# A change to a kernel

A Trainium2 kernel in Tile. Each change is traced through the code before it is run; then its result is given, and at the end why.

## The inputs

From the reference program:

~~~python
D_MODEL = 2048
BATCH = 1
SEQ = 256
DEPTH = 1
DEC_BATCH = 8
DEC_SEQ = 8
PAST_LEN = 2048
PAGE_SIZE = 128
D_A = D_MODEL // 2
CHUNK = 128
SGU_GROUPS = 8
SGU_HEAD = D_A // SGU_GROUPS
D_B = D_MODEL // 2
CONV_WIDTH = 31
N_MEM = 256
N_MEM_HEADS = 4
D_C = D_MODEL // 2
MEM_HEAD_DIM = D_C // N_MEM_HEADS
N_BRANCH = 3
D_FF = 4 * D_MODEL
N_IN = 2 * D_A + 2 * D_B + D_C + N_BRANCH * D_MODEL
SPLITS = [D_A, 2 * D_A, 2 * D_A + D_B, 2 * D_A + 2 * D_B, 2 * D_A + 2 * D_B + D_C]
EPS = 1e-6
kernel_name = "gated_parallel_sgu_conformer_memattn_decoder_step"
_first_inputs = setup_inputs
_narrow_inputs = setup_inputs
~~~

The reference program's inputs, by name, type and shape:

~~~text
x_prompt: float32 [1, 256, 2048]
x_sample: float32 [8, 8, 2048]
mem_prompt: float32 [1, 256, 2048]
cache_mem_k: float32 [1, 8, 256, 4, 256]
cache_mem_v: float32 [1, 8, 256, 4, 256]
state_conv: float32 [1, 8, 30, 1024]
attn_norm_g: float32 [1, 2048]
w_in: float32 [1, 2048, 11264]
b_gate: float32 [1, 6144]
sgu_ln_g: float32 [1, 1024]
sgu_ln_b: float32 [1, 1024]
sgu_w: float32 [1, 8, 128, 128]
sgu_b: float32 [1, 8, 128]
w_a_out: float32 [1, 1024, 2048]
conv_w: float32 [1, 31, 1024]
conv_b: float32 [1, 1024]
conv_ln_g: float32 [1, 1024]
conv_ln_b: float32 [1, 1024]
w_b_out: float32 [1, 1024, 2048]
mem_norm_g: float32 [1, 2048]
w_mem_kv: float32 [1, 2048, 2048]
w_c_out: float32 [1, 1024, 2048]
w_o: float32 [1, 2048, 2048]
mlp_norm_g: float32 [1, 2048]
w_up: float32 [1, 2048, 8192]
w_down: float32 [1, 8192, 2048]
final_norm_g: float32 [2048]
~~~

## The kernel

This version passes the check below. Parts that the changes do not touch are left out, as marked.

~~~python
from collections import defaultdict
from contextlib import ExitStack
import concourse.bass as bass
import concourse.tile as tile
from concourse import mybir
from concourse.masks import make_identity
from concourse._compat import with_exitstack
F32 = mybir.dt.float32
F32R = mybir.dt.float32r
AF = mybir.ActivationFunctionType
ALU = mybir.AluOpType
AX = mybir.AxisListType
D = 2048
NP, NS, NT = 256, 64, 320
DEPTH_LOAD = 4
RAW_BUFS = 3
DEPTH_SPLIT = 2
EPS = 1e-6
CONV_PACE = 0.75
WARM = 5
class PacedVector:
    HALF = ("tensor_scalar", "tensor_copy")
    def __init__(self, engine):
        self.engine = engine
        self.spent = 0.0
    def __getattr__(self, name):
        fn = getattr(self.engine, name)
        def call(*args, **kw):
            out = kw["out"] if "out" in kw else args[0]
            n = out.size() // out.partition_size()
            self.spent += 0.08 + n * (0.0006 if name in self.HALF else 0.00105)
            return fn(*args, **kw)
        return call
@with_exitstack
def decoder_step_kernel(
    ctx: ExitStack,
    tc: tile.TileContext,
    x_prompt, x_sample, mem_prompt, cache_k, cache_v, state_conv,
    attn_g, w_in, b_gate, sgu_ln_g, sgu_ln_b, sgu_w, sgu_b, w_a_out,
    conv_w, conv_b, conv_ln_g, conv_ln_b, w_b_out, mem_g, w_kv,
    w_c_out, w_o, mlp_g, w_up, w_down, final_g,
    y_prompt, y_sample, out_k, out_v, out_hist_p, out_hist_s, out_chunk_v,
):
    nc = tc.nc
    V = PacedVector(nc.vector)
    pool = ctx.enter_context(tc.tile_pool(name="sb", bufs=1))
    psum = ctx.enter_context(tc.tile_pool(name="ps", bufs=1, space=bass.MemoryType.PSUM))
    counter = [0]
    def sb(shape, tag, dt=F32, bufs=1, name=None):
        counter[0] += 1
        return pool.tile(shape, dt, tag=tag, name=f"{name or tag}_{counter[0]}", bufs=bufs)
    def ps_main(shape):
        counter[0] += 1
        return psum.tile(shape, F32, tag="main", name=f"acc_{counter[0]}", bufs=6)
    def ps_misc(shape):
        counter[0] += 1
        return psum.tile(shape, F32, tag="misc", name=f"misc_{counter[0]}", bufs=2)
    def tmp():
        return sb([128, NT], "tr", bufs=3)
    def f32(ap):
        return ap.bitcast(F32)
    def split(hi, lo, src):
        nc.scalar.activation(hi, src, AF.Copy)
        V.tensor_tensor(out=lo, in0=src, in1=f32(hi), op=ALU.subtract)
    def split_scaled(hi, lo, src, g):
        nc.scalar.activation(hi, src, AF.Copy, scale=g)
        V.scalar_tensor_tensor(
            out=lo, in0=src, scalar=g, in1=f32(hi), op0=ALU.mult, op1=ALU.subtract
        )
    delayed = []
    clock = [0]
    def after(n, fn):
        delayed.append((clock[0] + n, fn))
    def run_delayed():
        clock[0] += 1
        due = [d for d in delayed if d[0] <= clock[0]]
        for d in due:
            delayed.remove(d)
            d[1]()
    def newton(r, v, t):
        V.tensor_tensor(out=t, in0=r, in1=r, op=ALU.mult)
        V.tensor_tensor(out=t, in0=t, in1=v, op=ALU.mult)
        V.tensor_scalar(t, t, -0.5, 1.5, op0=ALU.mult, op1=ALU.add)
        V.tensor_tensor(out=r, in0=r, in1=t, op=ALU.mult)
    def flush():
        while delayed:
            delayed.pop(0)[1]()
    def rstd_chain(v, r, t, sums, scale, then=None, gap=1, between=()):
        V.tensor_scalar(v, sums, scale, EPS, op0=ALU.mult, op1=ALU.add)
        def root():
            nc.scalar.activation(r, v, AF.Sqrt)
        def invert():
            V.reciprocal(r, r)
        def refine():
            newton(r, v, t())
            if then:
                then()
        for k, fn in enumerate((root, invert, refine)):
            if gap:
                after((k + 1) * gap, fn)
            else:
                fn()
                for other in between[k:k + 1]:
                    other()
    def rstd_row(v, sums, scale):
        r = sb([128, NT], "rstd")
        rstd_chain(v, r, tmp, sums, scale)
        return r
    def rstd_col(sums, scale, n=1, then=None, gap=1, between=()):
        c = sb([128, 3, 4], "rs", bufs=2)
        v, t, r = c[:, 0, :n], c[:, 1, :n], c[:, 2, :n]
        rstd_chain(v, r, lambda: t, sums, scale, then, gap, between)
        return r
    groups = []
    def add_group(src, k0, nk, n0, kind, key):
        groups.append(dict(src=src, k0=k0, nk=nk, n0=n0, kind=kind, key=key))
    win = w_in[0]
    for n in range(2):
        add_group(win, 0, 16, 3072 + 512 * n, "T", ("glu_b", n))
        add_group(win, 0, 16, 2048 + 512 * n, "T", ("glu_a", n))
    for n in range(2):
        add_group(win, 0, 16, 4096 + 512 * n, "T", ("q", n))
    for n in range(4):
        add_group(w_kv[0], 0, 16, 512 * n, "N", ("kv", n))
    for n in range(4):
        add_group(win, 0, 16, 9216 + 512 * n, "T", ("gC", n))
    for n in range(2):
        add_group(win, 0, 16, 512 * n, "T", ("u", n))
    for n in range(2):
        add_group(win, 0, 16, 1024 + 512 * n, "T", ("v", n))
    for n in range(4):
        add_group(w_c_out[0], 0, 8, 512 * n, "T", ("wC", n))
    for n in range(4):
        add_group(win, 0, 16, 5120 + 512 * n, "T", ("gA", n))
        add_group(w_a_out[0], 0, 8, 512 * n, "T", ("wA", n))
    for n in range(4):
        add_group(win, 0, 16, 7168 + 512 * n, "T", ("gB", n))
        add_group(w_b_out[0], 0, 8, 512 * n, "T", ("wB", n))
    for n in range(4):
        add_group(w_o[0], 0, 16, 512 * n, "T", ("wo", n))
    for f in range(4):
        for n in range(4):
            add_group(w_up[0], 0, 16, 2048 * f + 512 * n, "T", ("up", 4 * f + n))
        for n in range(4):
            add_group(w_down[0], 16 * f, 16, 512 * n, "T", ("down", 4 * f + n))
    halves = []
    first = {}
    for g in groups:
        first[g["key"]] = len(halves)
        for h in range(g["nk"] // 2):
            halves.append((g, h))
    NH = len(halves)
# ... lines 153 to 155 left out
    def pieces(j):
        return (slice(0, 1), slice(1, 2)) if j == 0 else (slice(0, 2),)
    def load_to(i):
        while issued[0] <= min(i, NH - 1):
            j = issued[0]
            g, h = halves[j]
            t = sb([128, 2, 512], "wraw", bufs=RAW_BUFS, name="wraw")
            r0 = (g["k0"] + 2 * h) * 128
            src = g["src"][r0:r0 + 256, g["n0"]:g["n0"] + 512].rearrange("(k p) n -> p k n", p=128)
            for ks in pieces(j):
                nc.sync.dma_start(t[:, ks], src[:, ks])
            raws[j] = t
            issued[0] += 1
    def columns(j, k):
        raw, tiles = parts[j][1][:, k], [p[:, k] for p in parts[j][::2]]
        if halves[j][0]["key"][0] == "q":
            raw = raw.rearrange("p (i j) -> p j i", j=2)
            tiles = [p.rearrange("p (j i) -> p j i", j=2) for p in tiles]
        return [raw] + tiles
    def split_part(j, k):
        g, h = halves[j]
        t, hi = columns(j, k)[:2]
        nc.scalar.activation(hi, t, AF.Copy, scale=col("attn_g", 2 * h + k))
    def residue_part(j, k):
        g, h = halves[j]
        t, hi, lo = columns(j, k)
        V.scalar_tensor_tensor(
            out=lo, in0=t, scalar=col("attn_g", 2 * h + k), in1=f32(hi),
            op0=ALU.mult, op1=ALU.subtract,
        )
    def split_alloc(j):
        hi = sb([128, 2, 512], "whi", F32R, bufs=3, name="whi")
        parts[j] = [hi, raws.pop(j)]
    def residue_alloc(j):
        parts[j].append(sb([128, 2, 512], "wlo", F32R, bufs=3, name="wlo"))
    def split_to(i):
        while issued[1] <= min(i, NH - 1):
            j = issued[1]
            issued[1] += 1
            split_alloc(j)
            if halves[j][0]["src"] is win:
                for k in range(2):
                    split_part(j, k)
            else:
                nc.scalar.activation(parts[j][0], parts[j][1], AF.Copy)
    def residue_to(i):
        while issued[2] <= min(i, NH - 1):
            j = issued[2]
            issued[2] += 1
            residue_alloc(j)
            if halves[j][0]["src"] is win:
                for k in range(2):
                    residue_part(j, k)
            else:
                hi, t, lo = parts[j]
                V.tensor_tensor(out=lo, in0=t, in1=f32(hi), op=ALU.subtract)
    side = defaultdict(list)
    def spread(lo, hi, steps):
        slots = [i for i in range(lo, hi) if not ends[i]] or [lo]
        for s, fn in enumerate(steps):
            side[slots[s * len(slots) // len(steps)]].append(fn)
    def later(at, fn):
        side[at].append(fn)
    S = {}
    def prologue():
        rest = sb([104, 128], "tr", bufs=3, name="vrows")
        S["rest"] = rest
        ag = sb([16, 128], "tr", bufs=3, name="agrows")
        nc.sync.dma_start(ag, attn_g[0].rearrange("(r c) -> r c", c=128))
        xn = sb([128, 2, D], "T1", name="xn")
        xs = sb([64, D], "T2", name="xs")
        xp_v = x_prompt[0].rearrange("(t p) d -> p t d", p=128)
        xs_v = x_sample.rearrange("b s d -> (b s) d")
        def x_load(c0, w):
            cs = slice(c0, c0 + w)
            nc.sync.dma_start(xn[:, :, cs], xp_v[:, :, cs])
            nc.sync.dma_start(xs[:, cs], xs_v[:, cs])
        S["x_load"] = x_load
        for j, (c0, w) in enumerate(((0, 256), (256, 256), (512, 512))):
# ... lines 235 to 249 left out
        S["col"] = {"attn_g": 104}
        for name, src, n in (
            ("mlp_g", mlp_g, 16), ("mem_g", mem_g, 16), ("b_gate", b_gate, 48),
            ("conv_b", conv_b, 8), ("conv_ln_g", conv_ln_g, 8), ("conv_ln_b", conv_ln_b, 8),
        ):
            nc.gpsimd.dma_start(rest[r0:r0 + n, :], src[0].rearrange("(r c) -> r c", c=128))
            S["col"][name] = r0
            r0 += n
# ... lines 258 to 274 left out
    def x_in_step(m):
        pt = ps_misc([128, 512])
        for a, p, c0 in S["toks"]:
            nc.tensor.transpose(
                pt[:, c0:c0 + p], a[:, 128 * m:128 * (m + 1)], S["ident"][:p, :p]
            )
        split(S["hh"][:, m], S["hl"][:, m], pt[:, :NT])
    def early_steps():
        ident = S["ident"]
        ss = {}
        def vec_step():
            vp = ps_misc([128, 512])
            nc.tensor.transpose(vp[:, :104], S["rest"], ident[:104, :104])
            nc.scalar.activation(S["vecs"][:, :104], vp[:, :104], AF.Copy)
            mask = sb([128, 4], "rowmask")
            V.tensor_reduce(
                mask, ident.rearrange("p (h b s) -> p b h s", h=4, b=4), axis=AX.XY, op=ALU.add
            )
            S["mask"] = mask
        def sq_step(c, i):
            a, p, c0 = S["toks"][i]
            d = sb([128, 512], "at", bufs=3)
            nc.scalar.activation(
                d[:p], a[:, 512 * c:512 * (c + 1)], AF.Square, accum_out=S["xss"][:p, i, c:c + 1]
            )
        def rstd_step():
            tot = sb([128, 3], "xst3")
            V.tensor_reduce(tot, S["xss"], axis=AX.X, op=ALU.add)
            ss["r"] = rstd_col(tot, 1.0 / D, 3, spread_step)
        def spread_step():
            for i, (a, p, c0) in enumerate(S["toks"]):
                b = ss[i] = sb([128, 128], "at", bufs=3)
                V.tensor_copy(b[:p], ss["r"][:p, i:i + 1].to_broadcast([p, 128]))
        def row_step():
            pr = ps_misc([128, 512])
            for i, (a, p, c0) in enumerate(S["toks"]):
                nc.tensor.matmul(pr[:, c0:c0 + p], ss[i][:p], ident[:p, :p], start=True, stop=True)
            S["rstd1"] = sb([128, NT], "rstd1")
            nc.scalar.activation(S["rstd1"], pr[:, :NT], AF.Copy)
# ... lines 314 to 317 left out
    def col(name, i):
        c = S["col"][name] + i
        return S["vecs"][:, c:c + 1]
    def conv_setup():
# ... lines 322 to 327 left out
        for g in range(2):
            nc.sync.dma_start(
                hist[:, g], state_conv[0, 4 * g:4 * g + 4].rearrange("b t c -> (b t) c")
            )
        nc.sync.dma_start(cwn, conv_w[0])
        nc.sync.dma_start(out_hist_s[0, :, 0:14, :], state_conv[0, :, 8:22, :])
        for t in cx:
            nc.gpsimd.memset(t[:, :, 0:30], 0.0)
        cw = sb([128, 8, 31], "cw")
        S["cw"] = cw
        steps = []
        def cw_step():
            p = ps_misc([128, 8, 64])
            for ct in range(8):
                nc.tensor.transpose(
                    p[:, ct, :31], cwn[:, 128 * ct:128 * (ct + 1)], ident[:31, :31]
                )
            nc.scalar.activation(cw, p[:, :, :31], AF.Copy)
        steps.append(cw_step)
        def hist_step(ct):
            p = ps_misc([128, 2, 256])
            for g in range(2):
                nc.tensor.transpose(
                    p[:, g, :120], hist[:, g, 128 * ct:128 * (ct + 1)], ident[:120, :120]
                )
            dst = cx[ct // 4][:, ct % 4, 286:590].rearrange("p (b w) -> p b w", w=38)
            for g in range(2):
                nc.scalar.activation(
                    dst[:, 4 * g:4 * g + 4, 0:30],
                    p[:, g, :120].rearrange("p (b t) -> p b t", t=30), AF.Copy,
                )
# ... lines 359 to 361 left out
    def cx_of(ct):
        return S["cx"][ct // 4][:, ct % 4]
    def conv_step(ct, w):
# ... lines 365 to 368 left out
        wc = S["cw"][:, ct, w:w + 1]
        for out, src in ((o, c[:, w:w + NP]), (os_, cs[:, :, w:w + 8])):
            if w == 0:
                V.tensor_scalar(out, src, wc, col("conv_b", ct), op0=ALU.mult, op1=ALU.add)
            else:
                V.scalar_tensor_tensor(
                    out=out, in0=src, scalar=wc, in1=out, op0=ALU.mult, op1=ALU.add
                )
    def conv_state_steps():
        ident = S["ident"]
        steps = []
        def prompt(g):
            p = ps_misc([128, 4, 128])
            for i in range(4):
                nc.tensor.transpose(p[:, i], cx_of(4 * g + i)[:, 158:286], ident)
            t = sb([128, 512], "at", bufs=3)
            nc.scalar.activation(t, p.rearrange("p a b -> p (a b)"), AF.Copy)
            nc.gpsimd.dma_start(out_hist_p[0, 0, :, 512 * g:512 * (g + 1)], t[98:128, :])
        def sample(g):
            p = ps_misc([128, 4, 128])
            d = sb([128, 4, 128], "at", bufs=3)
            for i in range(4):
                c = cx_of(4 * g + i)[:, 286:590].rearrange("p (b w) -> p b w", w=38)
# ... lines 392 to 394 left out
            for i in range(4):
                nc.tensor.transpose(p[:, i], d[:, i], ident)
            t = sb([128, 512], "at", bufs=3)
            nc.scalar.activation(t, p.rearrange("p a b -> p (a b)"), AF.Copy)
            for b in range(8):
# ... lines 400 to 406 left out
    def conv_ln_steps():
        dc = S["dc"]
        steps = []
        st = {}
        def sum_step(c0, c1):
            if c0 == 1:
                st["acc"] = sb([128, NT], "lnacc", name="lnacc")
                V.tensor_tensor(out=st["acc"], in0=dc[:, 0], in1=dc[:, 1], op=ALU.add)
                c0 = 2
            for c in range(c0, c1):
                V.tensor_tensor(out=st["acc"], in0=st["acc"], in1=dc[:, c], op=ALU.add)
        steps.append(lambda: sum_step(1, 4))
        steps.append(lambda: sum_step(4, 8))
        def mean_step():
            st["m"] = ps_misc([128, 512])
            nc.tensor.matmul(st["m"][:, :NT], S["ones"], st["acc"], start=True, stop=True)
            for c in range(4):
                V.tensor_tensor(out=dc[:, c], in0=dc[:, c], in1=st["m"][:, :NT], op=ALU.subtract)
        def mean2_step():
            for c in range(4, 8):
                V.tensor_tensor(out=dc[:, c], in0=dc[:, c], in1=st["m"][:, :NT], op=ALU.subtract)
        steps += [mean_step, mean2_step]
        def sq_step(c0, c1):
            for c in range(c0, c1):
                if c == 0:
                    nc.scalar.activation(st["acc"], dc[:, 0], AF.Square)
                else:
                    t = tmp()
                    nc.scalar.activation(t, dc[:, c], AF.Square)
                    V.tensor_tensor(out=st["acc"], in0=st["acc"], in1=t, op=ALU.add)
        for c in range(0, 8, 2):
            steps.append(lambda c=c: sq_step(c, c + 2))
        def var_step():
            v = ps_misc([128, 512])
            nc.tensor.matmul(v[:, :NT], S["ones"], st["acc"], start=True, stop=True)
            st["r"] = rstd_row(st["acc"], v[:, :NT], 1.0)
        steps.append(var_step)
        return steps, st
    def silu_step(c, st):
        if c == 0:
            flush()
        z, sg = S["dc"][:, c], tmp()
        g, b = col("conv_ln_g", c), col("conv_ln_b", c)
        V.tensor_tensor(out=z, in0=z, in1=st["r"], op=ALU.mult)
        after(1, lambda: nc.scalar.activation(sg, z, AF.Sigmoid, bias=b, scale=g))
        def scale():
            V.tensor_scalar(z, z, g, b, op0=ALU.mult, op1=ALU.add)
            V.tensor_tensor(out=z, in0=z, in1=sg, op=ALU.mult)
        after(2, scale)
    def yb_step(c):
        if c == 0:
            S["yb"] = [sb([128, 8, NT], t, F32R, name="yb") for t in ("T4a", "T4b")]
        split(S["yb"][0][:, c], S["yb"][1][:, c], S["dc"][:, c])
# ... lines 460 to 472 left out
        steps = []
        def tr_step(g0):
            p = ps_misc([128, 4, 128])
            for i in range(4):
                nc.tensor.transpose(p[:, i], wn[:, g0 + i], ident)
            nc.scalar.activation(wT[:, g0:g0 + 4], p, AF.Copy)
        steps += [lambda: tr_step(0), lambda: tr_step(4)]
        def bd_step():
            for b in range(8):
                nc.gpsimd.dma_start(
                    bd[64 + 8 * b:72 + 8 * b, :, 8 * b:8 * b + 8], wT[0:8, :, 0:8]
                )
            lngb = sb([128, 2, 1024], "T5", name="lngb")
            nc.gpsimd.dma_start(lngb[:, 0], sgu_ln_g[0].partition_broadcast(128))
            nc.gpsimd.dma_start(lngb[:, 1], sgu_ln_b[0].partition_broadcast(128))
            S["lngb"] = lngb
        steps.append(bd_step)
        return steps
    def vnat_alloc():
        v01 = sb([128, 2, 1024], "T7", name="vnat01")
        v2b = sb([128, 2, 1024], "T4a", name="vnat2")
        S["vnat"] = (v01[:, 0], v01[:, 1], v2b[:, 0])
        S["sgub"] = v2b[:, 1].rearrange("p (g t) -> p g t", g=8)
        nc.gpsimd.dma_start(
            v2b[:, 1], sgu_b[0].rearrange("g t -> (g t)").partition_broadcast(128)
        )
    TOKW = (0, 128, 192)
    def v_tr_step(n, tt, tiles):
        p = ps_misc([128, 4, 128])
        for i in range(4):
            nc.tensor.transpose(p[:, i], tiles[i][:, TOKW[tt]:TOKW[tt] + 128], S["ident"])
        nc.scalar.activation(
            S["vnat"][tt][:, 512 * n:512 * (n + 1)], p.rearrange("p a b -> p (a b)"), AF.Copy
        )
    def v_ln_steps():
        vn = S["vnat"]
        st = {}
        def stats(tt):
            if tt == 0:
                st["mv"] = sb([128, 3, 2], "bnmv")
            bs = sb([128, 2, 6], "bnst", bufs=2)
            for i in range(2):
                V.bn_stats(bs[:, i], vn[tt][:, 512 * i:512 * (i + 1)])
            V.bn_aggr(st["mv"][:, tt], bs)
        def rstd():
            st["r"] = rstd_col(st["mv"][:, :, 1], 1.0, 3)
        def scale(tt, half):
            if tt == 0 and half == 0:
                flush()
            cs = slice(512 * half, 512 * (half + 1))
            v = vn[tt][:, cs]
            V.scalar_tensor_tensor(
# ... lines 525 to 530 left out
            )
            if tt == 2 and half == 1:
                nc.gpsimd.dma_start(
                    out_chunk_v[0].rearrange("b s c -> (b s) c"), vn[2][64:128, :]
# ... lines 535 to 539 left out
    def mix_step(g):
        vn, sgub, u = S["vnat"], S["sgub"], S["u"][:, g]
        p = ps_misc([128, 512])
        cs = slice(128 * g, 128 * (g + 1))
        for c in range(2):
            nc.tensor.matmul(
# ... lines 546 to 551 left out
        def finish():
            V.tensor_tensor(
                out=t[:, 0:NP].rearrange("p (c t) -> p c t", c=2),
                in0=p[:, 0:NP].rearrange("p (c t) -> p c t", c=2),
                in1=sgub[:, g:g + 1, :].to_broadcast([128, 2, 128]), op=ALU.add,
            )
            V.tensor_tensor(
                out=t[:, NP:NT].rearrange("p (b s) -> p b s", b=8),
                in0=p[:, NP:NT].rearrange("p (b s) -> p b s", b=8),
                in1=sgub[:, g:g + 1, 0:8].to_broadcast([128, 8, 8]), op=ALU.add,
            )
            V.tensor_tensor(out=u, in0=u, in1=t, op=ALU.mult)
        after(1, finish)
    def ya_step(g):
        if g == 0:
            flush()
            S["ya"] = sb([128, 2, 8, NT], "T2", F32R, name="ya")
        split(S["ya"][:, 0, g], S["ya"][:, 1, g], S["u"][:, g])
    def mem_load(i):
        if i == 0:
            S["mem"] = [None, None]
            S["mss"] = sb([128, 2, 2], "mss")
        t = sb([128, 2, 1024], ("T7", "T4a")[i], name="mem")
        nc.sync.dma_start(
            t, mem_prompt[0, :, 1024 * i:1024 * (i + 1)].rearrange("(t p) d -> p t d", p=128)
        )
        S["mem"][i] = t
    def mem_sq_step(i, t):
        for c in range(2):
            d = sb([128, 512], "at", bufs=3)
            src = S["mem"][i][:, t, 512 * c:512 * (c + 1)]
            acc = sb([128, 1], "ss", bufs=3)
            nc.scalar.activation(d, src, AF.Square, accum_out=acc)
            tot = S["mss"][:, 0, t:t + 1]
            if i == 0 and c == 0:
                V.tensor_copy(tot, acc)
            else:
                V.tensor_tensor(out=tot, in0=tot, in1=acc, op=ALU.add)
        if i == 1 and t == 1:
            S["mrstd"] = sb([128, 2], "mrstd")
            r = rstd_col(
                S["mss"][:, 0], 1.0 / D, 2, lambda: V.tensor_copy(S["mrstd"], r)
            )
    def mem_tr_step(k):
        if k == 0:
            S["mh"] = sb([128, 16, 256], "T1", F32R, name="mh")
            S["ml"] = sb([128, 16, 256], "T2", F32R, name="ml")
        p = ps_misc([128, 2, 256])
        for t in range(2):
            nc.tensor.transpose(
                p[:, 0, 128 * t:128 * (t + 1)],
                S["mem"][k // 8][:, t, 128 * (k % 8):128 * (k % 8 + 1)], S["ident"],
            )
        split_scaled(S["mh"][:, k], S["ml"][:, k], p[:, 0], col("mem_g", k))
    def kT_step(n, t, kn):
        if n == 0 and t == 0:
            S["kT"] = sb([128, 8, 256], "T7", name="kT")
        p = ps_misc([128, 4, 128])
        heads = kn.rearrange("p (h i j) -> p h j i", h=2, j=2)
        for j in range(4):
            nc.tensor.transpose(p[:, j], heads[:, j // 2, j % 2], S["ident"])
        nc.scalar.activation(S["kT"][:, 4 * n:4 * n + 4, 128 * t:128 * (t + 1)], p, AF.Copy)
    def attn_prompt_steps(h):
        st = {}
        kt = (2 * h, 2 * h + 1)
        def scores():
            if h == 0:
                S["ob"] = sb([128, 2, 8, NT], "T2", F32R, name="ob")
            st["sc"] = ps_misc([128, 2, 256])
            for t in range(2):
                for j in range(2):
                    nc.tensor.matmul(
                        st["sc"][:, t], S["q"][:, kt[j], 128 * t:128 * (t + 1)],
                        S["kT"][:, kt[j]], start=(j == 0), stop=(j == 1),
                    )
            after(1, peak)
            after(2, soft)
            after(3, scale)
        def peak():
            mx = sb([128, 2], "mx", bufs=2)
            V.reduce_max(mx, st["sc"], axis=AX.X)
            st["nb"] = sb([128, 2], "nb", bufs=2)
            V.tensor_scalar(st["nb"], mx, -1.0 / 16, None, op0=ALU.mult)
        def soft():
            st["p"] = sb([128, 2, 256], "at", bufs=3)
            st["sm"] = sb([128, 2], "sm", bufs=2)
            for t in range(2):
                nc.scalar.activation(
                    st["p"][:, t], st["sc"][:, t], AF.Exp, bias=st["nb"][:, t:t + 1],
                    scale=1.0 / 16, accum_out=st["sm"][:, t:t + 1],
                )
        def scale():
            r = sb([128, 2], "rr", bufs=2)
            V.reciprocal(r, st["sm"])
            for t in range(2):
                V.tensor_scalar(st["p"][:, t], st["p"][:, t], r[:, t:t + 1], None, op0=ALU.mult)
        def tr():
            pp = ps_misc([128, 2, 256])
            for mt in range(2):
                for t in range(2):
                    nc.tensor.transpose(
                        pp[:, mt, 128 * t:128 * (t + 1)],
                        st["p"][:, t, 128 * mt:128 * (mt + 1)], S["ident"],
                    )
            st["pT"] = sb([128, 2, 256], "at", bufs=3)
            nc.scalar.activation(st["pT"], pp, AF.Copy)
        def pv():
            o = ps_misc([128, 2, 256])
            for j in range(2):
                for mt in range(2):
                    nc.tensor.matmul(
                        o[:, j], S["vn"][:, mt, 128 * kt[j]:128 * (kt[j] + 1)],
                        st["pT"][:, mt], start=(mt == 0), stop=(mt == 1),
                    )
            split(S["ob"][:, 0, 2 * h:2 * h + 2, 0:NP], S["ob"][:, 1, 2 * h:2 * h + 2, 0:NP], o)
        return [scores, tr, pv]
    cache_seq = []
    for g in range(2):
        cache_seq += [("k", 4 * g + b) for b in range(4)] + [("v", 4 * g + b) for b in range(4)]
    cache_tiles = {}
    cache_next = [0]
    def cache_load():
        j = cache_next[0]
        if j >= len(cache_seq):
            return
        cache_next[0] += 1
        kind, b = cache_seq[j]
        t = sb([128, 2, 1024], ("T7", "T4a")[j % 2], name="cache")
        cache_tiles[(kind, b)] = t
        if kind == "v":
            src = cache_v[0, b].rearrange("m h d -> m (h d)")
            nc.gpsimd.dma_start(t, src.rearrange("(t p) c -> p t c", p=128))
            return
        rows = t.rearrange("p t (m h e) -> p (t m h) e", m=4, h=4)
        src = cache_k[0, b].rearrange("(k m) h (q e) -> q k (m h) e", k=32, q=4)
        for q in range(4):
            nc.sync.dma_start(rows[32 * q:32 * (q + 1)], src[q])
    def attn_sample_steps(g):
        st = {}
        steps = []
        def tr_k(b, i):
            rows = cache_tiles[("k", b)].rearrange(
                "p t (m h i j) -> p h j (t m) i", m=4, h=4, j=2
            )
            if i == 0:
                st["kT"] = sb([128, 8, 256], "T4b", name="kTb")
            for kt in range(4 * i, 4 * i + 4):
                V.transpose(
                    st["kT"][:, kt].rearrange("p (k m) -> p m k", k=32), rows[:, kt // 2, kt % 2]
                )
            if i == 1:
                cache_tiles.pop(("k", b))
                cache_load()
        def scores(b):
            sc = ps_misc([128, 512])
            for j in range(2):
                for h in range(4):
                    nc.tensor.matmul(
                        sc[32 * h:32 * h + 32, 0:256],
                        S["q"][:, 2 * h + j, NP + 32 * g:NP + 32 * g + 32],
                        st["kT"][:, 2 * h + j], start=(j == 0), stop=(j == 1),
                    )
            nb = sb([128, 2], "nb", bufs=2)
            sm = sb([128, 2], "sm", bufs=2)
            p = st["p"] = tmp()
            def peak():
                mx = sb([128, 2], "mx", bufs=2)
                V.reduce_max(mx[:, 0:1], sc[:, 0:256], axis=AX.X)
                V.tensor_scalar(nb[:, 0:1], mx[:, 0:1], -1.0 / 16, None, op0=ALU.mult)
            def soft():
                nc.scalar.activation(
                    p[:, 0:256], sc[:, 0:256], AF.Exp, bias=nb[:, 0:1], scale=1.0 / 16,
                    accum_out=sm[:, 0:1],
                )
            def scale():
                r = sb([128, 2], "rr", bufs=2)
                V.reciprocal(r[:, 0:1], sm[:, 0:1])
                V.tensor_scalar(
                    p[:, 0:256], p[:, 0:256], r[:, 0:1], S["mask"][:, b % 4:b % 4 + 1],
                    op0=ALU.mult, op1=ALU.mult,
                )
            after(1, peak)
            after(2, soft)
            after(3, scale)
        def tr_p(b):
            b4 = b % 4
            pp = ps_misc([128, 2, 256])
            for mt in range(2):
                nc.tensor.transpose(
                    pp[:, 0, 128 * mt:128 * (mt + 1)], st["p"][:, 128 * mt:128 * (mt + 1)], S["ident"]
                )
            if b4 % 2 == 0:
                st[("pT", b4 // 2)] = sb([128, 2, 256], "at", bufs=3)
            nc.scalar.activation(st[("pT", b4 // 2)][:, b4 % 2], pp[:, 0], AF.Copy)
        def pv(b):
            b4 = b % 4
            v = cache_tiles[("v", b)]
            if b4 == 0:
                st["o"] = ps_misc([128, 512])
            for mt in range(2):
                for h in range(4):
                    nc.tensor.matmul(
                        st["o"][32 * h:32 * h + 32, 0:256],
                        st[("pT", b4 // 2)][:, b4 % 2, 128 * mt + 32 * h:128 * mt + 32 * h + 32],
                        v[:, mt, 256 * h:256 * (h + 1)],
                        start=(b4 == 0 and mt == 0), stop=(b4 == 3 and mt == 1),
                    )
            cache_tiles.pop(("v", b))
            cache_load()
            if b4 == 3:
                st["os"] = tmp()
                nc.scalar.activation(st["os"][:, 0:256], st["o"][:, 0:256], AF.Copy)
        def fin():
            pp = ps_misc([128, 2, 256])
            for j in range(2):
                nc.tensor.transpose(
                    pp[:, j, 0:128], st["os"][:, 128 * j:128 * (j + 1)], S["ident"]
                )
            ob = S["ob"]
            for j in range(2):
                src = pp[:, j, 0:128].rearrange("p (h c) -> p h c", h=4)
                hi = ob[:, 0].rearrange("p (h j) t -> p h j t", j=2)[:, :, j, NP + 32 * g:NP + 32 * g + 32]
                lo = ob[:, 1].rearrange("p (h j) t -> p h j t", j=2)[:, :, j, NP + 32 * g:NP + 32 * g + 32]
                split(hi, lo, src)
        def T(b):
            return [lambda i=i: tr_k(b, i) for i in range(2)]
        def P(b):
            return [lambda: tr_p(b)]
        b0 = 4 * g
        steps += T(b0)
        for b in range(b0, b0 + 3):
            n = T(b + 1)
            steps += [lambda b=b: scores(b)] + n[:1] + P(b) + n[1:]
        v = [lambda b=b: pv(b) for b in range(b0, b0 + 4)]
        steps += [lambda: scores(b0 + 3)] + v[:2] + P(b0 + 3) + v[2:]
        return steps, fin
    def res_of(m):
        return S["res"][:, m]
    def x_back_step(m):
        if m == 0:
            S["res"] = sb([128, 16, NT], "T2", name="res")
        V.tensor_tensor(
            out=res_of(m), in0=f32(S["hh"][:, m]), in1=f32(S["hl"][:, m]), op=ALU.add
        )
    def mlp_rstd():
        p = ps_misc([128, 512])
        nc.tensor.matmul(p[:, :NT], S["ones"], S["sqacc"], start=True, stop=True)
        S["rstd2"] = rstd_row(S["sqacc"], p[:, :NT], 0.5)
    def final_load():
        S["fg"] = sb([128, D], "T7", name="fg")
        nc.gpsimd.dma_start(S["fg"], final_g.partition_broadcast(128))
        S["yn"] = [sb([128, D], t, name="yn") for t in ("T3a", "T3b", "T5")]
        S["fss"] = sb([128, 3, 8], "xss")
        V.memset(S["fss"], 0.0)
    def yn_of(tt):
        return S["yn"][tt]
    def final_step(n, tt):
        p = ps_misc([128, 4, 128])
        for i in range(4):
            nc.tensor.transpose(p[:, i], res_of(4 * n + i)[:, TOKW[tt]:TOKW[tt] + 128], S["ident"])
        flat = p.rearrange("p a b -> p (a b)")
        cs = slice(512 * n, 512 * (n + 1))
        d = sb([128, 512], "at", bufs=3)
        nc.scalar.activation(d, flat, AF.Square, accum_out=S["fss"][:, tt, n:n + 1])
        V.tensor_tensor(out=yn_of(tt)[:, cs], in0=flat, in1=S["fg"][:, cs], op=ALU.mult)
    def final_tile(m):
        p = (ps_misc if m % 2 else ps_main)([128, 512])
        for tt in range(3):
            nc.tensor.transpose(
                p[:, 128 * tt:128 * (tt + 1)], res_of(m)[:, TOKW[tt]:TOKW[tt] + 128], S["ident"]
            )
        return p
    def final_sums(m, p):
        for tt in range(3):
            src = p[:, 128 * tt:128 * (tt + 1)]
            acc = S["fss"][:, tt, 3 + m - 12:4 + m - 12]
            d = sb([128, 512], "at", bufs=3)[:, :128]
            nc.scalar.activation(d, src, AF.Square, accum_out=acc)
    def final_gain(m, p, tts=(0, 1, 2)):
        cs = slice(128 * m, 128 * (m + 1))
        for tt in tts:
            V.tensor_tensor(
                out=yn_of(tt)[:, cs], in0=p[:, 128 * tt:128 * (tt + 1)], in1=S["fg"][:, cs],
                op=ALU.mult,
            )
    def final_out(tiles):
# ... lines 838 to 851 left out
        ):
            cs = slice(c0, c0 + w)
            y, rc = yn_of(tt)[:, cs], r[:, tt:tt + 1]
            if k % 3 == 1:
                nc.scalar.activation(y, y, AF.Copy, scale=rc)
            else:
                V.tensor_scalar(y, y, rc, None, op0=ALU.mult)
            k += 1
            if tt < 2:
                nc.sync.dma_start(y_prompt[0, 128 * tt:128 * (tt + 1), cs], y)
            else:
                nc.sync.dma_start(ys[:, cs], y[64:128])
    def operand(key, kk):
        kind = key[0]
# ... lines 866 to 878 left out
    def act(out, in_, fn, **kw):
        nc.scalar.activation(out, in_, fn, **kw)
    def tt(out, in0, in1, op):
        V.tensor_tensor(out=out, in0=in0, in1=in1, op=op)
    def evac(key, mi, acc):
# ... lines 884 to 886 left out
        if kind in ("glu_b", "v", "gA", "gB", "gC"):
            if kind == "gC":
                if m == 0:
                    S["mg"] = sb([128, 16, NT], "T1", name="mg")
                g = S["mg"][:, m]
            else:
                g = gate[mi] = sb([128, NT], "sg", bufs=4)
            def nonlin():
                tt(g, a, S["rstd1"], ALU.mult)
                if kind == "v":
                    act(g, g, AF.Gelu_apprx_tanh)
                elif kind == "glu_b":
                    act(g, g, AF.Sigmoid)
                else:
                    act(g, g, AF.Sigmoid, bias=col("b_gate", 16 * "ABC".index(kind[1]) + m))
            if kind == "glu_b":
# ... lines 903 to 910 left out
            def put():
                c = cx_of(m)
                tt(c[:, 30:286], a[:, :NP], g[:, :NP], ALU.mult)
                tt(
                    c[:, 286:590].rearrange("p (b w) -> p b w", w=38)[:, :, 30:38],
                    a[:, NP:].rearrange("p (b s) -> p b s", s=8),
                    g[:, NP:].rearrange("p (b s) -> p b s", s=8), ALU.mult,
                )
            return [put]
        if kind == "u":
            if m == 0:
                S["u"] = sb([128, 8, NT], "T3a", name="u")
            u = S["u"][:, m]
            def gelu():
                tt(u, a, S["rstd1"], ALU.mult)
                act(u, u, AF.Gelu_apprx_tanh)
            return [gelu]
        if kind == "q":
            if m == 0:
                S["q"] = sb([128, 8, NT], "T5", name="q")
            return [lambda: tt(S["q"][:, m], a, S["rstd1"], ALU.mult)]
        if kind == "wC":
            return [lambda: tt(S["mg"][:, m], a, S["mg"][:, m], ALU.mult)]
        if kind in ("wA", "wB"):
            mg, g = S["mg"][:, m], gate[mi]
            if kind == "wB" and m == 0:
                S["moh"] = [sb([128, 8, NT], t, F32R, name="moh") for t in ("T3a", "T3b")]
                S["mol"] = [sb([128, 8, NT], t, F32R, name="mol") for t in ("T5", "T7")]
            stages = [lambda: tt(g, a, g, ALU.mult)]
            if kind == "wA":
                return stages + [lambda: tt(mg, mg, g, ALU.add)]
            hi, lo = S["moh"][m // 8][:, m % 8], S["mol"][m // 8][:, m % 8]
            def merge():
                tt(mg, mg, g, ALU.add)
                act(hi, mg, AF.Copy)
            return stages + [merge, lambda: tt(lo, mg, f32(hi), ALU.subtract)]
        if kind == "wo":
            if m == 0:
                S["sqacc"] = sb([128, NT], "lnacc", name="sqacc")
            r = res_of(m)
            t = tmp() if m else S["sqacc"]
            hi, lo = S["hh"][:, m], S["hl"][:, m]
            g = col("mlp_g", m)
            def add():
                tt(r, r, a, ALU.add)
                act(hi, r, AF.Copy, scale=g)
                act(t, r, AF.Square)
            def lower():
                V.scalar_tensor_tensor(
                    out=lo, in0=r, scalar=g, in1=f32(hi), op0=ALU.mult, op1=ALU.subtract
                )
                if m:
                    tt(S["sqacc"], S["sqacc"], t, ALU.add)
            return [add, lower]
        if kind == "up":
            if m == 0:
                S["ah"] = sb([128, 16, NT], "T1", F32R, name="ah")
                S["al"] = [sb([128, 8, NT], t, F32R, name="al") for t in ("T4a", "T4b")]
            t = tmp()
            hi, lo = S["ah"][:, m % 16], S["al"][m % 16 // 8][:, m % 8]
            def relu2():
                V.scalar_tensor_tensor(
                    out=t, in0=t, scalar=0.0, in1=t, op0=ALU.max, op1=ALU.mult
                )
                act(hi, t, AF.Copy)
            return [
                lambda: tt(t, a, S["rstd2"], ALU.mult), relu2,
                lambda: tt(lo, t, f32(hi), ALU.subtract),
            ]
        r = res_of(m % 16)
        return [lambda: tt(r, r, a, ALU.add)]
    pending = []
    def advance():
        for item in list(pending):
            item.pop(0)()
            if not item:
                pending.remove(item)
    def evac_kv(n, t, acc):
        r = S["mrstd"][:, t:t + 1]
        cs = slice(512 * (n % 2), 512 * (n % 2 + 1))
        if n < 2:
            dst = sb([128, 512], "at", bufs=3)
            i0 = first[("kv", n)] + 8
            side[i0].append(lambda: kT_step(n, t, dst))
        else:
            if n == 2 and t == 0:
                S["vn"] = sb([128, 2, 1024], "T4a", name="vn")
            dst = S["vn"][:, t, cs]
        nc.scalar.activation(dst, acc, AF.Copy, scale=r)
        out = out_k if n < 2 else out_v
        nc.gpsimd.dma_start(
            out[0, 0, 128 * t:128 * (t + 1)].rearrange("m h d -> m (h d)")[:, cs], dst
        )
    with tc.manual_schedule():
        prologue()
        f = first
        for i in range(1, 6):
            spread(i, i + 1, [lambda m=m: x_in_step(m) for m in (2 * i + 4, 2 * i + 5)])
        squares, stats = early_steps()
        spread(0, 4, squares)
        later(4, stats[0])
        for fn in [lambda: None] * 3 + [stats[1]]:
            later(6, fn)
        later(7, stats[2])
        later(5, lambda: spread(8, 16, conv_setup()))
        taps = [(ct, w) for ct in range(8) for w in range(31)]
        ready = {0: first[("glu_a", 0)] + 9, 4: first[("glu_a", 1)] + 9}
        b0 = first[("glu_a", 1)] + 9
        later(b0, lambda: spread(b0 + 1, b0 + 9, conv_state_steps()))
        q0, kv0, u0, c0 = f[("q", 0)], f[("kv", 0)], f[("u", 0)], f[("gC", 0)]
        v0, w0, a1, g0 = f[("v", 0)], f[("wC", 0)], f[("gA", 0)], f[("gB", 0)]
        later(16, lambda: mem_load(0))
        later(17, lambda: mem_load(1))
        spread(q0 - 10, q0, [lambda i=i, t=t: mem_sq_step(i, t) for i in range(2) for t in range(2)])
        spread(q0, q0 + 16, [lambda k=k: mem_tr_step(k) for k in range(16)])
        def attn_begin():
            hs = [attn_prompt_steps(h) for h in range(4)]
            (s0, t0, v0_), (s1, t1, v1), (s2, t2, v2), (s3, t3, v3) = hs
            steps = [s0, s1, t0, t1, v0_, s2, v1, s3, t2, t3, v2, v3]
            def loads():
                cache_load()
                cache_load()
            nop = lambda: None
            a, fin_a = attn_sample_steps(0)
            b, fin_b = attn_sample_steps(1)
            steps += [loads, nop, nop] + a + b[:2] + [fin_a] + b[2:] + [nop, fin_b]
            spread(c0 + 1, v0 + 7, steps)
        later(c0, attn_begin)
        later(v0 + 7, vnat_alloc)
        later(v0 + 7, lambda: spread(v0 + 8, v0 + 15, sgu_setup()))
        later(w0 + 2, lambda: spread(w0 + 3, w0 + 13, v_ln_steps()))
        spread(w0 + 12, a1 + 6, [lambda g=g: mix_step(g) for g in range(8)])
        spread(a1 + 1, a1 + 9, [lambda g=g: ya_step(g) for g in range(8)])
        ln0 = g0 - 24
        def ln_begin():
            steps, st = conv_ln_steps()
            steps += [lambda: None] * 2 + [lambda c=c: silu_step(c, st) for c in range(8)]
            spread(ln0 + 1, g0, steps)
        later(ln0, ln_begin)
        spread(g0, g0 + 7, [lambda c=c: yb_step(c) for c in range(8)])
        wo0 = f[("wo", 0)]
        spread(wo0, wo0 + 32, [lambda m=m: x_back_step(m) for m in range(16)])
        up0 = f[("up", 0)]
        later(up0 + 3, mlp_rstd)
        later(up0 + 40, final_load)
        for n in range(3):
            d0 = f[("down", 12 + n)] + 8
            spread(d0, d0 + 3, [lambda n=n, tt=tt: final_step(n, tt) for tt in range(3)])
        backlog = 0.0
        def span(i):
            return 3.2 if halves[i][0]["kind"] == "T" else 2.6
        def pace(i, p, n):
            while taps and i >= ready[taps[0][0] // 4 * 4]:
                late = i >= ln0 or (taps[0][0] < 4 and i >= u0 + 6)
                if not late and backlog + V.spent > CONV_PACE * span(i) * (p + 1) / n:
                    break
                conv_step(*taps.pop(0))
        def fill(i, p, n, busy):
            run_delayed()
            k = -(-len(side[i]) // (n - p))
            for _ in range(k):
                side[i].pop(0)()
            if not busy:
                pace(i, p, n)
        accs, last_tiles = {}, {}
        for i, (g, h) in enumerate(halves):
            if i:
                load_to(i + DEPTH_LOAD)
            V.spent = 0.0
            if i:
                split_to(i + DEPTH_SPLIT)
                residue_to(i + DEPTH_SPLIT - 1)
            key = g["key"]
            hi, _, lo = parts.pop(i)
            last = h == g["nk"] // 2 - 1
            if i == 0:
                for mi in range(4):
                    accs[mi] = ps_main([128, 512])
                for k in range(2):
                    for xs_, ws in ((0, hi), (1, hi), (0, lo)):
                        for mi in range(4):
                            nc.tensor.matmul(
                                accs[mi][:, :NT], ws[:, k, 128 * mi:128 * (mi + 1)],
                                operand(key, k)[xs_], start=(k == 0 and xs_ == 0 and ws is hi),
                                stop=False,
                            )
                    x_in_step(2 + 2 * k)
                    x_in_step(3 + 2 * k)
                    split_to(1 + k)
                    residue_to(1 + k)
                    if k == 0:
                        load_to(4)
                        S["x_load"](1536, 512)
            elif g["kind"] == "T":
                for mi in range(4):
                    if h == 0:
                        accs[mi] = ps_main([128, 512])
                    a = accs[mi][:, :NT]
                    c = 2 * (mi % 2) + mi // 2 if key[0] == "q" else mi
                    ms = slice(128 * c, 128 * (c + 1))
                    for k in range(2):
                        kk = 2 * h + k
                        xh, xl = operand(key, kk)
                        nc.tensor.matmul(a, hi[:, k, ms], xh, start=(kk == 0), stop=False)
                        nc.tensor.matmul(a, hi[:, k, ms], xl, start=False, stop=False)
                        nc.tensor.matmul(
                            a, lo[:, k, ms], xh, start=False, stop=(last and k == 1)
                        )
                    if last:
                        stages = evac(key, mi, accs[mi])
                        stages.pop(0)()
                        advance()
                        if stages:
                            pending.append(stages)
                        if i == NH - 1:
                            for m in {1: (12,), 2: (13,), 3: (14, 15)}.get(mi, ()):
                                last_tiles[m] = final_tile(m)
                                final_sums(m, last_tiles[m])
                                if m > 12:
                                    final_gain(m - 1, last_tiles[m - 1])
                    if mi == (3 if last else 1):
                        residue_to(i + DEPTH_SPLIT)
                    if not last:
                        advance()
                    fill(i, mi, 4, last)
            else:
                for t in range(2):
                    if h == 0:
                        accs[t] = ps_main([128, 512])
                    ms = slice(128 * t, 128 * (t + 1))
                    for k in range(2):
                        kk = 2 * h + k
                        mh, ml = S["mh"][:, kk, ms], S["ml"][:, kk, ms]
                        nc.tensor.matmul(accs[t], mh, hi[:, k], start=(kk == 0), stop=False)
                        nc.tensor.matmul(accs[t], mh, lo[:, k], start=False, stop=False)
                        nc.tensor.matmul(
                            accs[t], ml, hi[:, k], start=False, stop=(last and k == 1)
                        )
                    advance()
                    if t == 0:
                        residue_to(i + DEPTH_SPLIT)
                    if last:
                        evac_kv(key[1], t, accs[t])
                    fill(i, t, 2, last)
            while side[i]:
                side[i].pop(0)()
            backlog = max(0.0, backlog + V.spent - span(i))
        final_out(last_tiles)
        left = [i for i in side if side[i]]
        assert not left, left
_INS = ['x_prompt', 'x_sample', 'mem_prompt', 'cache_mem_k', 'cache_mem_v', 'state_conv', 'attn_norm_g',
        'w_in', 'b_gate', 'sgu_ln_g', 'sgu_ln_b', 'sgu_w', 'sgu_b', 'w_a_out', 'conv_w', 'conv_b',
        'conv_ln_g', 'conv_ln_b', 'w_b_out', 'mem_norm_g', 'w_mem_kv', 'w_c_out', 'w_o', 'mlp_norm_g',
        'w_up', 'w_down', 'final_norm_g']
_OUTS = [((1, 256, 2048), 'float32'), ((8, 8, 2048), 'float32'), ((1, 1, 256, 4, 256), 'float32'),
         ((1, 1, 256, 4, 256), 'float32'), ((1, 1, 30, 1024), 'float32'), ((1, 8, 30, 1024), 'float32'),
         ((1, 8, 8, 1024), 'float32')]
def kernel(**inputs):
    import numpy as _np
    import concourse.bacc as _bacc
    import concourse.tile as _tile
    from concourse import mybir as _mybir
    from concourse.bass_utils import run_bass_kernel_spmd as _run
    nc = _bacc.Bacc("TRN2", target_bir_lowering=False, num_devices=1)
    arrays, args = {}, []
    for name in _INS:
        a = _np.ascontiguousarray(inputs[name])
        arrays[f"in_{name}_dram"] = a
        args.append(nc.dram_tensor(f"in_{name}_dram", a.shape, _mybir.dt.from_np(a.dtype), kind="ExternalInput").ap())
    for i, (shape, dtype) in enumerate(_OUTS):
        dt = _mybir.dt.from_np(_np.dtype(dtype))
        args.append(nc.dram_tensor(f"out_{i}_dram", shape, dt, kind="ExternalOutput").ap())
    with _tile.TileContext(nc) as tc:
        decoder_step_kernel(tc, *args)
    r = _run(nc, [arrays], core_ids=[0])
    got = tuple(r.results[0][f"out_{i}_dram"] for i in range(len(_OUTS)))
    return got
~~~

## The check

Each version is built for the chip and then run in the instruction-level simulator with its race detector on. The run must end, and the outputs must be finite and agree with the reference within bounds. A version can fail by a data race, a semaphore race, a deadlock, NaN or inf, wrong values, a read of memory that it has not written, or a refusal by the build. The simulator fills memory that was never written with NaN and refuses most reads of bytes that still belong to an earlier tile. Tile gives a tile its slot at its first write; tiles of one tag take their slots in the order in which the code first writes them, while other ready work may be reordered; a deadlock over slots is found when the kernel is built. The race detector takes semaphore waits and drains, with what follows from them, as order. Queue order serves between TensorE's matmuls and transposes, except in the row-tile case below; on another engine it does not order a compute instruction's write after an earlier compute instruction's read, whatever the distance. It also counts as data races, when nothing orders them, two engines on one PSUM bank and 32-partition quadrant, reads included; two matmuls from different row tiles of one tiling mode into one bank and quadrant; and two Pool instructions in which different Q7 cores both read or both write the same 16 partitions, the cores being counted from each operand's start partition. A wait on an engine's compute instruction covers its earlier compute instructions. Most reads of SBUF or PSUM bytes last written under another tensor's name are refused, padding included.

## Change 1, to the kernel above

~~~diff
--- before.py
+++ after.py
@@ -18,8 +18,9 @@
 EPS = 1e-6
 CONV_PACE = 0.75
 WARM = 5
+QUARTER = (0, 1)
 class PacedVector:
-    HALF = ("tensor_scalar", "tensor_copy")
+    RATE = {"tensor_scalar": 0.0006, "tensor_copy": 0.0006, "transpose": 0.0023}
     def __init__(self, engine):
         self.engine = engine
         self.spent = 0.0
@@ -28,7 +29,7 @@
         def call(*args, **kw):
             out = kw["out"] if "out" in kw else args[0]
             n = out.size() // out.partition_size()
-            self.spent += 0.08 + n * (0.0006 if name in self.HALF else 0.00105)
+            self.spent += 0.08 + n * self.RATE.get(name, 0.00105)
             return fn(*args, **kw)
         return call
 @with_exitstack
@@ -684,8 +685,11 @@
             return
         rows = t.rearrange("p t (m h e) -> p (t m h) e", m=4, h=4)
         src = cache_k[0, b].rearrange("(k m) h (q e) -> q k (m h) e", k=32, q=4)
+        at = max(S["half"] + 1, S.get("quarter", 0))
         for q in range(4):
-            nc.sync.dma_start(rows[32 * q:32 * (q + 1)], src[q])
+            part = slice(32 * q, 32 * (q + 1))
+            later(at + (q + QUARTER[b > 1]) // 2, lambda q=q, p=part: nc.sync.dma_start(rows[p], src[q]))
+        S["quarter"] = at + 2
     def attn_sample_steps(g):
         st = {}
         steps = []
@@ -1033,7 +1037,7 @@
             nop = lambda: None
             a, fin_a = attn_sample_steps(0)
             b, fin_b = attn_sample_steps(1)
-            steps += [loads, nop, nop] + a + b[:2] + [fin_a] + b[2:] + [nop, fin_b]
+            steps += [loads] + [nop] * 6 + a + [nop, nop, fin_a, nop, nop, nop] + b + [nop, fin_b]
             spread(c0 + 1, v0 + 7, steps)
         later(c0, attn_begin)
         later(v0 + 7, vnat_alloc)
@@ -1077,6 +1081,7 @@
             if i:
                 load_to(i + DEPTH_LOAD)
             V.spent = 0.0
+            S["half"] = i
             if i:
                 split_to(i + DEPTH_SPLIT)
                 residue_to(i + DEPTH_SPLIT - 1)
~~~

### Trace

1. The hunks, in order.
   - `QUARTER = (0, 1)`: a new constant, indexed by `b > 1`.
   - `HALF` becomes `RATE`, with 0.0023 for `transpose`. It is read in `call` and touches only `V.spent`, so only how many conv taps `pace` emits.
   - `cache_load`: the four `nc.sync.dma_start` calls of a "k" tile (tags T7/T4a, shape [128, 2, 1024]) become entries in `side[...]`. `S["quarter"]` is new.
   - The attention list: three spacers after `loads` become six entries plus `loads`, `fin_a` moves ahead of all of `b`, and further nops are added.
   - `S["half"] = i` is set at each half.

2. Names. `S["half"]` is set before any `fill(i, ...)`, and `cache_load` runs only from side entries, so the name exists. `S.get("quarter", 0)` covers the first call. `QUARTER[b > 1]` indexes with a bool: 0 for b = 0, 1 and 1 otherwise. The lambda binds `q` and `p`; `rows` and `src` are locals of that one call, so later calls do not rebind them. `self.RATE` is a class attribute, so `__getattr__` is not entered for it. Operands and engines of the DMAs are unchanged.

3. Does a deferred quarter land after its reader? That needs the slots. Offsets are counted from c0. gC is 4×8 halves, u 2×8, so v0 = c0+48. The range c0+1 to c0+54 has 54 halves. The definition of `ends` is left out; its use with `spread` and the name suggest the last half of each group (7, 15, 23, 31, 39, 47), leaving 48 slots. The step count is 12 prompt + 1 + 6 + 20 + 6 + 20 + 2 = 67 (each sample list: 2 + 3·4 + 6 = 20). Step s goes to slot 48s//67.

4. First trips.
   - `loads` is s=12, slot 8, offset 10. k0: `at` = 11, quarters at 11, 11, 12, 12; `quarter` = 13. k1: `at` = 13, quarters at 13, 13, 14, 14; `quarter` = 15.
   - `tr_k(0,0)` is s=19, slot 13, offset 16. All of k0 was issued by 12.
   - `tr_k(0,1)` at 17 loads k2: `at` = 18, with (q+1)//2 giving 18, 19, 19, 20; `quarter` = 20.
   - `tr_k(1,0)` is s=22, offset 18, after k1's 14.
   - `tr_k(1,1)` is s=24, offset 20: k3 gets `at` = 21, quarters 21, 22, 22, 23.
   - `tr_k(2,0)` is s=26, slot 18, offset 21; k2 ended at 20. This margin is one half, the tightest of this group.
   - `tr_k(3,0)` is s=30, slot 21, offset 25, after 23.

5. Middle and last trips.
   - `pv(2)` s=37, offset 30: k4 at 31, 32, 32, 33. `pv(3)` s=38, offset 32: k5 `at` = max(33, 33), quarters 33, 34, 34, 35.
   - `tr_k(4,0)` s=45 and `tr_k(4,1)` s=46 both fall in slot 32, offset 37. k4 ended at 33. k6 then goes 38, 39, 39, 40.
   - `tr_k(5,0)` s=48, offset 40, after 35. `tr_k(5,1)` s=50, offset 41: k7 at 42, 43, 43, 44.
   - `tr_k(6,0)` s=52, offset 43, after k6's 40. `tr_k(7,0)` s=56, slot 40, offset 46, after 44.
   
   Every read is traced at least one half after its tile's last quarter. If no half were excluded, 54 slots would give `tr_k(2,0)` slot 26·54//67 = 20, offset 21, and its loader `tr_k(0,1)` slot 16, offset 17: again q3 at 20.

6. Are entries ever put into a half already drained? `at` is at least `half + 1`, and `while side[i]` empties only the current half. Entries at end halves such as 39 are drained too, since that loop runs for every half. The final `assert not left` sees nothing: the last is at 44.

7. Slot order and deadlock. T7 receives k0, k2, v0, v2, k4, k6, v4, v6; T4a the odd ones. Can a v tile's immediate write overtake a deferred k on one tag? v0 is loaded inside `tr_k(2,1)`, after all k2 quarters; v1 inside `tr_k(3,1)`, after k3. The same holds for v4 and v5. Before k0, the T7 tile `kT` is last read by prompt scores and T4a `vn` by the last prompt `pv`, s=11, ahead of `loads`. `vnat_alloc` at offset 55 follows `pv(7)` at 52.

8. The sync queue now holds a quarter waiting for vector transposes, with weights behind it. Could this be a cycle? k2's q0 at 18 waits for `tr_k(0,1)` traced at 17; the vector work before that needs weights up to half about 19, loaded with lead 4 and therefore queued earlier. The wait points backward only. The same argument covers k3, k6 and k7, and k4/k5 wait for `pv` matmuls of halves 30 and 32, which need weights queued earlier.

9. Do new step positions break the `after` chains? `tr_p(b)` needs `scale`, three `fill` calls after `scores`. `scores(0)` is the first of `side[18]`, so p=0; peak, soft and scale run at p=1, 2, 3; `tr_p(0)` is in 19. `scores(1)` sits second in 20 (p=1), scale at 21, p=0; `tr_p(1)` is 22. `scores(6)` at 45, p=0, and `tr_p(6)` at 46. `scores(7)` 49, `tr_p(7)` 51. Prompt: s0 and s1 at offset 1 (p=0, 1), t0 at 2, whose first `run_delayed` comes after scale 0; t1 at 3; s3 and t2 share 6, but t2 uses s2 from 4; t3 is at 8.

10. Rotations. "at" (3 slots): pT2 and p3 are live together, and pT3 takes the slot p2 left after t2; no waiting loop. "misc" (2): `o` is held over `tr_p(3)`, whose `pp` takes the slot of sc3, read by soft much earlier. "tr" (3): `os` lives from 32 to 34 and `fin_a` (s=41, slot 29) reads it before any `scores(4)`. T4b: `tr_k(b+1,0)` follows `scores(b)` in list order, so the single kTb slot is freed first.

11. `fin_a` now precedes `b`; it writes `ob` columns NP to NP+31 from its own `os`. `fin_b` is s=66, slot 47, offset 54, before w0 at 64 reads `ob`. `q` in T5 is last read at 49, before `sgu_setup` begins at 55.

12. Pacing. A dearer transpose emits fewer taps, but `late` forces the first four channels out at u0+6 and the rest from ln0, neither an end half under the group counts, so `dc` is complete before `sum_step` at ln0+1. `conv_step` is partly left out; the tap order and deadlines are printed and kept.

13. Race view: the four quarters write disjoint partitions (32q to 32q+32) of one tile; Tile orders transposes after them and the next tile's first write after the release. The riskiest access is `tr_k(2,0)` reading k2 one half after q3; it is closed by `at + (q + QUARTER[b > 1]) // 2` giving at most `at + 2` = 20 against 21. No fault was found in the printed lines, so a pass is expected.

Verdict before the run: it passes the check (chance of passing: 92 in 100).

### Result

The version passed the check.

## Why change 1 passed

A near version read memory that it had not written, or went out of bounds:

~~~text
RuntimeError: Attempt to read data for sbuf tensor cache_616_4511 (id: 495) accessed memory that's potentially conflicting with
  - cache_600_4367 (line 52, id: 484)
~~~

From that version to this one:

~~~diff
--- before.py
+++ after.py
@@ -1038,5 +1038,5 @@
             a, fin_a = attn_sample_steps(0)
             b, fin_b = attn_sample_steps(1)
-            steps += [loads] + [nop] * 6 + a + b[:2] + [fin_a] + b[2:] + [nop, fin_b]
+            steps += [loads] + [nop] * 6 + a + [nop, nop, fin_a, nop, nop, nop] + b + [nop, fin_b]
             spread(c0 + 1, v0 + 7, steps)
         later(c0, attn_begin)
~~~

With `cache_load` deferred, the code must leave room between a load and the first `tr_k` of its tile. The last quarter is traced at `at + (q + QUARTER[b > 1]) // 2`, two halves after `at` for b > 1. A transpose traced earlier reads partitions 96 to 127 before the DMA that fills them has been traced. Tile cannot order a read after a write that comes later in the code.

It broke most easily between `pv(2)` and `tr_k(4,0)`. In the near version the list has 62 entries: `pv(2)` (s=37) falls at offset 33 from c0, so k4's quarters go to 34, 35, 35, 36. But `b[:2]` follows `a` at once, and `tr_k(4,0)` (s=39) falls at 35. Quarter 3 was not yet traced, so those bytes were still the previous T7 tile's. The message says this: one `cache` tile read where another's data lie. The pair is likely k4 over v2; the message gives only tile numbers. k5 is also late there: `tr_k(5,0)` and quarter 3 share offset 38, with the transpose listed first.

Here `a + [nop, nop, fin_a, nop, nop, nop] + b` puts six entries between. k4's quarters go to 31, 32, 32, 33 and `tr_k(4,0)` to 37. The rule, trace the write before the read, comes from the code and the message.

On a chip. No chip run of this version is shown, and a pass in the simulator leaves that open.

The trace in hindsight. The forecast was right. Step 5 decided it: k4 ends at 33, `tr_k(4,0)` falls at 37; k5 ends at 35, `tr_k(5,0)` at 40. Recounted with 67 entries over 48 slots, these hold, as do the offsets of step 4.

Step 1 is false in "three spacers after `loads`": the old list has `[loads, nop, nop]`, two nops; the new one has six. The later steps do not use that number.

Step 13 named `tr_k(2,0)`, 20 against 21, as riskiest. That is the smallest margin here, but the near run points to the k4 hand-over, which step 5 had closed.

Step 3 inferred `ends`, whose definition is left out. The pass settles the open doubts on slot deadlock (steps 7, 8 and 10) for the build and simulator.

To carry over. When a tile's load is split into pieces deferred to later loop slots, compute for each tile the slot of its last piece and of its first reader, above all where two step lists join; the last piece must be traced first if that reader reads its bytes.
